# A change to a kernel

A Trainium2 kernel in raw Bass for eight cores. Each change is traced through the code before it is run; then its result is given, and at the end why.

## The inputs

From the reference program:

~~~python
D_MODEL = 1024
BATCH = 4
SEQ = 4096
DEPTH = 1
CONV_DIM = D_MODEL
CONV_GROUPS = 8
CONV_K = 3
MLSTM_HEADS = 4
MLSTM_DQK = 128
MLSTM_DV = 256
MLSTM_DIM = MLSTM_HEADS * MLSTM_DV
CHUNK = 128
D_FF = 2816
N_MOD = 6
EPS = 1e-6
IN_SIZES = (CONV_DIM, CONV_DIM, CONV_DIM,
            MLSTM_HEADS * MLSTM_DQK, MLSTM_HEADS * MLSTM_DQK,
            MLSTM_DIM, MLSTM_DIM, MLSTM_HEADS, MLSTM_HEADS,
            D_MODEL, D_MODEL)
N_IN = 3 * CONV_DIM + 2 * MLSTM_HEADS * MLSTM_DQK + 2 * MLSTM_DIM + 2 * MLSTM_HEADS + 2 * D_MODEL
F_GATE_OFFSET = 3 * CONV_DIM + 2 * MLSTM_HEADS * MLSTM_DQK + 2 * MLSTM_DIM + MLSTM_HEADS
kernel_name = "hybrid_conv_mlstm_adaln_block"
def setup_inputs(seed: int = 0) -> dict:
    key = jax.random.key(seed)
    ks = jax.random.split(key, 20)
    f32 = jnp.float32
    nrm = lambda k, shape, scale: jax.random.normal(k, shape, f32) * scale
    b_in = nrm(ks[6], (DEPTH, N_IN), 0.01)
    f_bias = jnp.linspace(3.0, 6.0, MLSTM_HEADS, dtype=f32)
    b_in = b_in.at[:, F_GATE_OFFSET:F_GATE_OFFSET + MLSTM_HEADS].add(f_bias)
    return {
        "x": nrm(ks[0], (BATCH, SEQ, D_MODEL), 1.0),
        "c": nrm(ks[1], (BATCH, D_MODEL), 1.0),
        "w_ada": nrm(ks[2], (DEPTH, D_MODEL, N_MOD * D_MODEL), 0.5 * D_MODEL ** -0.5),
        "b_ada": nrm(ks[3], (DEPTH, N_MOD * D_MODEL), 0.01),
        "g_norm_mix": 1.0 + nrm(ks[4], (DEPTH, D_MODEL), 0.05),
        "w_in": nrm(ks[5], (DEPTH, D_MODEL, N_IN), D_MODEL ** -0.5),
        "b_in": b_in,
        "conv_mix_w": nrm(ks[7], (DEPTH, CONV_K, CONV_DIM), CONV_K ** -0.5),
        "mlstm_head_g": 1.0 + nrm(ks[8], (DEPTH, MLSTM_HEADS, MLSTM_DV), 0.05),
        "w_proj_conv": nrm(ks[9], (DEPTH, CONV_DIM, D_MODEL), CONV_DIM ** -0.5),
        "w_proj_mlstm": nrm(ks[10], (DEPTH, MLSTM_DIM, D_MODEL), MLSTM_DIM ** -0.5),
        "w_out": nrm(ks[11], (DEPTH, D_MODEL, D_MODEL), D_MODEL ** -0.5),
        "g_norm_ffn": 1.0 + nrm(ks[12], (DEPTH, D_MODEL), 0.05),
        "w_up": nrm(ks[13], (DEPTH, D_MODEL, 2 * D_FF), D_MODEL ** -0.5),
        "conv_ffn_w": nrm(ks[14], (DEPTH, CONV_K, D_FF), CONV_K ** -0.5),
        "w_down": nrm(ks[15], (DEPTH, D_FF, D_MODEL), D_FF ** -0.5),
        "g_final": 1.0 + nrm(ks[16], (D_MODEL,), 0.05),
    }
~~~

## The kernel

This version passes the check below. Parts that the changes do not touch are left out, as marked.

~~~python
import itertools
import numpy as np
import concourse.bass as bass
import concourse.mybir as mybir
from concourse.bass_utils import run_bass_kernel_spmd
from contextlib import ExitStack
F32 = mybir.dt.float32
BF16 = mybir.dt.bfloat16
AF = mybir.ActivationFunctionType
ALU = mybir.AluOpType
AX = mybir.AxisListType
D = 1024
NIN = 8200
DFF = 2816
EPS = 1e-6
O_XIN, O_BG, O_CG, O_Q, O_K, O_V, O_O, O_IG, O_FG, O_GC, O_GM = 0, 1024, 2048, 3072, 3584, 4096, 5120, 6144, 6148, 6152, 7176
NSLOT = 6
NFF = 22
HAL = 4
NPF = 16
PLAST = 124
C0 = 16
NTP = C0 + 1024
PC_B, PC_ADA, PC_GMIX, PC_GFFN, PC_CW, PC_CWF, PC_GH, PC_BG, PC_FLAG, PC_C = 0, 56, 104, 112, 120, 144, 210, 218, 226, 227
NPC = 235
class Res:
    __slots__ = ("name", "w", "r")
    def __init__(self, name):
        self.name = name
        self.w = None
        self.r = {}
def RL(name, n):
    return [Res(f"{name}{i}") for i in range(n)]
class Sched:
    def __init__(self, nc, es):
# ... lines 36 to 45 left out
        self.semobj = dict(self.sem)
# ... lines 47 to 49 left out
    def _deps(self, e, reads, writes, own=False):
        deps = {}
        def add(ev, same_ok):
# ... lines 53 to 68 left out
    def _wait(self, e, deps):
        eng = self.engs[e]
        seen = self.seen[e]
        for k, v in deps.items():
            if seen.get(k, 0) >= v:
                continue
            eng.wait_ge(self.semobj[k], v)
            seen[k] = v
# ... lines 77 to 84 left out
    def op(self, e, fn, reads=(), writes=(), inc=True, own=False):
        self._wait(e, self._deps(e, reads, writes, own))
        ins = fn(self.engs[e])
        if inc:
            ins.then_inc(self.sem[e], 1)
            self.cnt[e] += 1
            self.pending[e] = False
            ev = (e, self.cnt[e])
        else:
            self.pending[e] = True
            ev = (e, self.cnt[e] + 1)
        self._mark(ev, reads, writes)
        return ins
    def dma(self, q, out, in_, reads=(), writes=(), **kw):
        dq = self.dq[q]
        i = dq["next"]
        dq["next"] = (i + 1) % len(dq["sems"])
        deps = self._deps(q, reads, writes)
        if dq["vals"][i] > 0:
            k = (q, i)
            if deps.get(k, 0) < dq["vals"][i]:
                deps[k] = dq["vals"][i]
        self._wait(q, deps)
        ins = self.engs[q].dma_start(out=out, in_=in_, **kw)
        ins.then_inc(dq["sems"][i], 16)
        dq["vals"][i] += 16
        self._mark(((q, i), dq["vals"][i]), reads, writes)
        return ins
    def reuse(self, news, olds):
        for n in news:
            for o in olds:
                if o.w is not None:
                    k, v = o.w
                    if n.r.get(k, 0) < v:
                        n.r[k] = v
                for k, v in o.r.items():
                    if n.r.get(k, 0) < v:
                        n.r[k] = v
    def barrier(self, engines=("pe", "act", "dve"), queues=("sp",)):
# ... lines 124 to 128 left out
        for e in engines:
            self._wait(e, {k: v for k, v in deps.items() if k != e or e in ("act", "dve")})
# ... lines 131 to 134 left out
def _build(plan, rec):
    nc = bass.Bass("TRN2", target_bir_lowering=False)
    dram = lambda name, shape, kind="ExternalInput": nc.dram_tensor(name, list(shape), F32, kind=kind).ap()
    x_d = dram("xin", [4096, D])
    pcol_d = dram("pcol", [128, NPC])
    badar_d = dram("bada_row", [1, 2048])
    brow_d = dram("b_row", [1, 1536])
# ... lines 142 to 152 left out
    with ExitStack() as es:
        S = Sched(nc, es)
        def sb(name, shape, dt=F32):
            return es.enter_context(nc.sbuf_tensor(name, list(shape), dt))
# ... lines 157 to 160 left out
        onesb = sb("onesb", [128, 128], BF16)
        pcol = sb("pcol_t", [128, NPC])
        modc = sb("modc", [128, 48])
        G1 = sb("G1", [128, 8])
# ... lines 165 to 172 left out
        bvbc = sb("bvbc", [128, D], BF16)
# ... lines 174 to 179 left out
        xt = [sb(f"xt{i}", [128, D]) for i in range(2)]
        xnb = [sb(f"xnb{i}", [128, D], BF16) for i in range(4)]
        sqj = sb("sqj", [128, D], BF16)
        stat = sb("stat", [128, 64])
        gmt = {n: sb("gm_" + n, [128, 64]) for n in ("abs", "e", "logf", "alpha", "b", "tmp", "wG", "sold", "dmin", "wGp")}
        gmr = {n: sb("gr_" + n, [1, 72]) for n in ("arow", "grow", "mb", "mp", "sold")}
        acol = sb("gm_acol", [128, 1])
        graw = sb("graw", [128, 16, 8])
        graws = sb("graws", [128, 9, 8])
        psum = es.enter_context(nc.psum_tensor("psum", [128, 8, 512], F32))
# ... lines 190 to 197 left out
        def at(region, o, shape, dt=F32):
            n = 1
            for s_ in shape[1:]:
                n *= s_
            b0 = off[region] + o
            if dt == BF16:
                assert b0 % 4 == 0 and (n * 2) % 4 == 0, (region, o, shape)
                v = flat[0:shape[0], b0 // 4:b0 // 4 + n // 2].bitcast(BF16)
            else:
                v = flat[0:shape[0], b0 // 4:b0 // 4 + n]
            if len(shape) == 3:
                v = v.rearrange("p (a b) -> p a b", b=shape[2])
            elif len(shape) == 4:
                v = v.rearrange("p (a b c) -> p a b c", b=shape[2], c=shape[3])
            return v
        hT = at("A", 0, [128, 8, NTP], BF16)
        sgoT = at("B", 0, [128, 8, NTP], BF16)
        qT = at("C", 0, [128, 4, NTP], BF16)
        kT = at("C", 8320, [128, 4, NTP], BF16)
        zT = at("C", 0, [128, 8, NTP], BF16)
        ktok = at("D", 0, [128, 9, 512], BF16)
        vaug = at("D", 9216, [128, 9, 4, 257], BF16)
        ycT = at("E", 0, [128, 8, NTP], BF16)
        x1 = at("D", 0, [128, 8, D])
        xt += [at("C", i * 4096, [128, D]) for i in range(4)] + [at("A", i * 4096, [128, D]) for i in range(4)]
        xs_t = at("F", 0, [128, NTP])
        u_t = at("F", 4160, [128, NTP + 2])
        t3_t = at("F", 8336, [128, NTP])
        sgf_t = [at("F", 0, [128, NTP]), at("F", 8336, [128, NTP])]
        Sm = [at("F", 12512 + i * 1024, [128, 4, 128], BF16) for i in range(2)]
        Xs = [at("F", 14560, [128, 4, 257])]
        sg_t = [at("F", i * 2080, [128, NTP], BF16) for i in range(2)]
        zc_t = [at("F", 4160 + i * 4160, [128, NTP]) for i in range(2)]
        badabc = at("F", 18688, [128, 512])
        act_t = ([at("B", j * 2080, [128, NTP], BF16) for j in range(8)] + [at("C", j * 2080, [128, NTP], BF16) for j in range(8)]
                 + [at("F", j * 2080, [128, NTP], BF16) for j in range(6)])
        as_t = [at("F", 12480 + i * 4168, [128, NTP + 2]) for i in range(2)]
        t3f_t = [at("E", 16640 - 8320 + i * 4160, [128, NTP]) for i in range(2)]
        xnp = ([at("D", i * 2048, [128, D], BF16) for i in range(13)] + [at("E", i * 2048, [128, D], BF16) for i in range(3)])
        kwp = at("B", 0, [128, 16, 512], BF16)
        hTp = [at("F", i * 8192, [128, 8, 512], BF16) for i in range(2)]
        MT = at("F", 0, [128, 8, 512], BF16)
        nsb = at("F", 16384, [128, 512])
        shn = [at("F", 18432 + i * 2048, [128, 512]) for i in range(2)]
        bkbc = at("E", 3 * 2048, [128, 512], BF16)
# ... lines 243 to 248 stand in the diff
        r_wslot = RL("wslot", NSLOT)
        r_xt = RL("xt", 10)
        r_xnb = RL("xnb", 4)
        r_bank = RL("bank", 8)
        r_const, r_pc, r_mod, r_G1, r_G2, r_scol, r_wgate = (Res(n) for n in ("const", "pc", "mod", "G1", "G2", "scol", "wgate"))
        r_gt1, r_gt2, r_gfin, r_bv, r_bk, r_sqj, r_mc, r_uh, r_ah, r_y = (
# ... lines 255 to 260 stand in the diff
            b = state["bank"]
            while b in state["resv"]:
                b = (b + 1) % 8
            state["bank"] = (b + 1) % 8
            return b
        def next_run4():
            b = state["bank"]
            b = 4 if 0 < b <= 4 else 0
            state["bank"] = (b + 4) % 8
# ... lines 270 to 274 left out
        def spec_src(spec):
            name, t, kc, ncol = spec
            src = {"ada": wada_d, "in": win_d, "pc": wpc_d, "pm": wpm_d, "out": wout_d, "ua": wua_d, "ug": wug_d, "dn": wdn_d}[name]
            return src[:, t:t + kc * ncol]
        W = {"issue": 0, "use": 0, "free": list(range(NSLOT)), "slot_of": {}, "limit": 5}
        def slot_view(i, kc, ncol):
            return wslot[i][:].rearrange("p k n -> p (k n)")[:, 0:kc * ncol].rearrange("p (k n) -> p k n", n=ncol)
        def issue_w(i, spec):
            _, _, kc, ncol = spec
            S.dma("pool", slot_view(i, kc, ncol).rearrange("p k n -> p (k n)"), spec_src(spec), writes=[r_wslot[i]],
                  max_dma_last_dim=8192)
        def pump_w():
            while W["free"] and W["issue"] < min(W["limit"], len(plan)):
                i = W["free"].pop(0)
                issue_w(i, plan[W["issue"]])
                W["slot_of"][W["issue"]] = i
                W["issue"] += 1
        def load_w(name, t, kc=8, ncol=512):
            spec = (name, t, kc, ncol)
            if plan is None:
# ... lines 295 to 299 left out
            pump_w()
            k = W["use"]
            assert plan[k] == spec, (k, plan[k], spec)
            assert k in W["slot_of"], f"weight tile {k} {spec} has no slot"
            W["use"] += 1
            return W["slot_of"][k]
        def free_w(*slots):
            if plan is None:
                return
            for i in slots:
                W["free"].append(i)
            pump_w()
        def allow_w(limit, res):
            if plan is None:
                return
            k, v = res.w
            S._wait("pool", {k: v})
            W["limit"] = limit
            pump_w()
        T = 4096
        IN_X, IN_B, IN_C, IN_Q, IN_K, IN_V, IN_O, IN_GC, IN_GM = (t * T for t in (0, 2, 4, 6, 7, 8, 10, 12, 14))
# ... lines 321 to 334 stand in the diff
        S.op("dve", lambda e: e.memset(mcarry[:], 0.0), writes=[r_mc])
        S.op("dve", lambda e: e.memset(uhalo[:], 0.0), writes=[r_uh])
        S.op("dve", lambda e: e.memset(ahalo[:], 0.0), writes=[r_ah])
        r_graw, r_graws = Res("graw"), Res("graws")
        S.op("dve", lambda e: e.memset(graw[:, :, 0:4], -1e30), writes=[r_graw])
        S.op("dve", lambda e: e.memset(graw[:, :, 4:8], 1e4), writes=[r_graw])
        S.op("dve", lambda e: e.memset(graws[:, :, 0:4], -1e30), writes=[r_graws])
        S.op("dve", lambda e: e.memset(graws[:, :, 4:8], 1e4), writes=[r_graws])
        S.op("act", lambda e: e.activation(out=scol[:], in_=pcol[:, PC_C:PC_C + 8], func=AF.Silu), reads=[r_pc], writes=[r_scol])
        QS = 128.0 ** -0.5
        S.op("dve", lambda e: e.tensor_scalar(out=bqs[:], in0=pcol[:, PC_B + 24:PC_B + 28], scalar1=QS, scalar2=None, op0=ALU.mult),
             reads=[r_pc], writes=[r_pc])
        S.op("dve", lambda e: e.tensor_copy(out=scolbc[:], in_=scol[:].rearrange("p (k o) -> p k o", o=1).to_broadcast([128, 8, 128])),
             reads=[r_scol], writes=[r_scol])
        def ada_cols(n):
            si = load_w("ada", n * T)
            b = next_bank()
            for cb in range(4):
                for k in range(8):
                    S.op("pe", lambda e: e.matmul(psum[:, b, cb:cb + 1], lhsT=wslot[si][:, k, cb * 128:(cb + 1) * 128], rhs=scol[:, k:k + 1],
                                                  start=(k == 0), stop=(k == 7)),
                         reads=[r_scol, r_wslot[si]], writes=[r_bank[b]], inc=(cb == 3 and k == 7))
            S.op("dve", lambda e: e.tensor_tensor(out=modc[:, n * 4:n * 4 + 4], in0=psum[:, b, 0:4], in1=pcol[:, PC_ADA + n * 4:PC_ADA + n * 4 + 4],
                                                  op=ALU.add), reads=[r_bank[b], r_pc], writes=[r_mod])
            free_w(si)
        r_bada = Res("badabc")
        def ada_bcast(n, dst, r_dst, half):
            si = load_w("ada", n * T)
            row0 = half * 512 + (0 if n < 6 else 1024)
            S.dma("sp", badabc, badar_d[:, row0:row0 + 512].partition_broadcast(128), writes=[r_bada])
            b = next_bank()
            for k in range(8):
                S.op("pe", lambda e: e.matmul(psum[:, b, :], lhsT=scolbc[:, k, :], rhs=wslot[si][:, k, :], start=(k == 0), stop=(k == 7)),
                     reads=[r_scol, r_wslot[si]], writes=[r_bank[b]], inc=(k == 7))
            S.op("dve", lambda e: e.tensor_tensor(out=dst[:, half * 512:(half + 1) * 512], in0=psum[:, b, :], in1=badabc, op=ALU.add),
                 reads=[r_bank[b], r_bada], writes=[r_dst])
            free_w(si)
        def gain(dst, r_dst, sc0, g0):
            S.op("dve", lambda e: e.scalar_tensor_tensor(out=dst[:], in0=modc[:, sc0:sc0 + 8], scalar=1.0, in1=pcol[:, g0:g0 + 8],
                                                         op0=ALU.add, op1=ALU.mult), reads=[r_mod, r_pc], writes=[r_dst])
        SH1, SH2 = 0, 24
        def rms_root(src, r_src, p=128):
            ssq, r_ssq = stat_col()
            S.op("act", lambda e: e.activation(out=sqj[0:p, :], in_=src, func=AF.Square, accum_out=ssq[0:p]),
                 reads=r_src, writes=[r_sqj, r_ssq])
            sd, r_sd = stat_col()
            S.op("act", lambda e: e.activation(out=sd[0:p], in_=ssq[0:p], func=AF.Sqrt, scale=1.0 / D, bias=EPS),
                 reads=[r_ssq], writes=[r_sd])
            return sd, r_sd
        def recip(sd, r_sd, p=128):
            rs, r_rs = stat_col()
            S.op("dve", lambda e: e.reciprocal(out=rs[0:p], in_=sd[0:p]), reads=[r_sd], writes=[r_rs])
            return rs[0:p], r_rs
        def rms_rstd(src, r_src, p=128):
            return recip(*rms_root(src, r_src, p), p)
        def norm_parts(src, r_src, dst, r_dst, p=128):
            sd, r_sd = rms_root(src, r_src, p)
            yield
            rs, r_rs = recip(sd, r_sd, p)
            S.op("dve", lambda e: e.tensor_scalar(out=dst, in0=src, scalar1=rs, scalar2=None, op0=ALU.mult),
                 reads=list(r_src) + [r_rs], writes=[r_dst])
        def norm_to(*a):
            for _ in norm_parts(*a):
                pass
        def load_x(row0, p=128, after=()):
            i = state["xt"]
            state["xt"] = 1 - i
            S.dma("sp", xt[i][0:p, :], x_d[row0:row0 + p, :], reads=after, writes=[r_xt[i]])
            return i
        def xproc(row0, p=128, after=()):
# ... lines 405 to 407 left out
            norm_to(xt[i][0:p, :], [r_xt[i]], xnb[j][0:p, :], r_xnb[j], p)
            return j
        def transp(*a):
            for _ in transp_blocks(*a):
                pass
        def transp_mm(tiles, k):
            n = sum(p for _, _, p in tiles)
            b = next_bank()
            c = 0
            for a, r_a, p in tiles:
                S.op("pe", lambda e: e.matmul(psum[:, b, c:c + p], lhsT=a[0:p, k * 128:(k + 1) * 128], rhs=identb[0:p, 0:p], start=True, stop=True),
                     reads=[r_a, r_const], writes=[r_bank[b]], inc=(c + p == n))
                c += p
# ... lines 421 to 427 stand in the diff
                S.op("dve", lambda e: e.tensor_scalar(out=dst[:, k, 0:n], in0=psum[:, b, 0:n], scalar1=G1[:, k:k + 1], scalar2=None, op0=ALU.mult),
                     reads=[r_bank[b], r_G1], writes=[r_dst[k]])
        def transp_blocks(tiles, dst, col0, r_dst, G, r_G, sh0, act_every=2):
            n = sum(p for _, _, p in tiles)
            for k in range(8):
                b = transp_mm(tiles, k)
                if k % act_every == 0:
                    S.op("act", lambda e: e.activation(out=dst[:, k, col0:col0 + n], in_=psum[:, b, 0:n], func=AF.Identity,
                                                       bias=modc[:, sh0 + k:sh0 + k + 1], scale=G[:, k:k + 1]),
                         reads=[r_bank[b], r_G, r_mod], writes=[r_dst[k]])
                else:
                    S.op("dve", lambda e: e.tensor_scalar(out=dst[:, k, col0:col0 + n], in0=psum[:, b, 0:n], scalar1=G[:, k:k + 1],
                                                          scalar2=modc[:, sh0 + k:sh0 + k + 1], op0=ALU.mult, op1=ALU.add),
                         reads=[r_bank[b], r_G, r_mod], writes=[r_dst[k]])
# ... lines 442 to 446 left out
        def proj_blocks(si, wcol0, src, reads_of, tbs, evac, ncol=512, after=None):
            wv = slot_view(si, 8, ncol)
            for (t0, n) in tbs:
                b = next_bank()
                for k in range(8):
                    S.op("pe", lambda e: e.matmul(psum[:, b, 0:n], lhsT=wv[:, k, wcol0:wcol0 + 128], rhs=src[:, k, t0:t0 + n],
                                                  start=(k == 0), stop=(k == 7)),
                         reads=[r_wslot[si]] + reads_of(k, t0, n), writes=[r_bank[b]], inc=(k == 7))
                evac(b, t0, n)
                if after is not None and (t0, n) == tbs[-1]:
# ... lines 457 to 464 left out
        def gate_front(raw, r_raw, nch):
# ... lines 466 to 476 left out
            b0, b1 = next_bank(), next_bank()
# ... lines 478 to 498 left out
        r_wGp = Res("wGp")
# ... lines 500 to 524 left out
        def gates_stage(nch, first):
# ... lines 526 to 529 left out
            for c in range(nch):
                S.op("dve", lambda e: e.tensor_tensor(out=row("mp", c), in0=row("mb", c), in1=row("arow", c), op=ALU.max), reads=[rg], writes=[rg])
                S.op("dve", lambda e: e.tensor_tensor(out=row("mb", c + 1), in0=row("mp", c), in1=row("grow", c), op=ALU.add), reads=[rg], writes=[rg])
                if first and c == 0:
                    S.op("dve", lambda e: e.tensor_scalar(out=row("mb", 1), in0=row("mb", 1), scalar1=pcol[0:1, PC_FLAG:PC_FLAG + 1],
                                                          scalar2=None, op0=ALU.mult), reads=[rg, r_pc], writes=[rg])
# ... lines 536 to 539 left out
            if first:
                S.op("dve", lambda e: e.tensor_scalar(out=row("sold", 1), in0=row("sold", 1), scalar1=pcol[0:1, PC_FLAG:PC_FLAG + 1],
                                                      scalar2=None, op0=ALU.mult), reads=[rg, r_pc], writes=[rg])
# ... lines 543 to 545 left out
            S.op("pe", lambda e: e.matmul(psum[:, b4, 0:ng], lhsT=onesf[0:1, :], rhs=row("mp", 0, nch), start=True, stop=True),
                 reads=[rg, r_const], writes=[r_bank[b4]])
            S.op("pe", lambda e: e.matmul(psum[:, b5, 0:ng], lhsT=onesf[0:1, :], rhs=row("sold", 0, nch), start=True, stop=True),
                 reads=[rg, r_const], writes=[r_bank[b5]])
            S.op("dve", lambda e: e.tensor_tensor(out=gmt["tmp"][:, 0:ng], in0=gmt["alpha"][:, 0:ng], in1=psum[:, b4, 0:ng], op=ALU.subtract),
                 reads=[rg, r_bank[b4]], writes=[rg])
            S.op("dve", lambda e: e.tensor_tensor(out=gmt["b"][:, 0:ng], in0=gmt["b"][:, 0:ng], in1=psum[:, b4, 0:ng], op=ALU.add),
                 reads=[rg, r_bank[b4]], writes=[rg])
            S.op("act", lambda e: e.activation(out=gmt["sold"][:, 0:ng], in_=psum[:, b5, 0:ng], func=AF.Copy), reads=[r_bank[b5]], writes=[r_gout])
            S.op("act", lambda e: e.activation(out=gmt["wG"][:, 0:ng], in_=gmt["tmp"][:, 0:ng], func=AF.Exp), reads=[rg], writes=[r_gout])
            S.op("act", lambda e: e.activation(out=gmt["dmin"][:, 0:ng], in_=gmt["b"][:, 0:ng], func=AF.Exp, scale=-1.0), reads=[rg], writes=[r_gout])
        r_gout = Res("gout")
        def gate_mm(src, r_src, c, cols, p, b):
            for k in range(8):
                S.op("pe", lambda e: e.matmul(psum[0:p, b, c * 8:c * 8 + 8], lhsT=src[:, k, cols:cols + p], rhs=wgate[:, k, :],
                                              start=(k == 0), stop=(k == 7)),
                     reads=[r_src[k], r_wgate], writes=[r_bank[b]], inc=(k == 7))
        def gate_evac(raw, r_raw, b, c0, c1, p):
# ... lines 564 to 573 stand in the diff
                n = XQ["n"]
                i = xbuf[n]
                row0, p = xseq[n]
                S.dma("sp", xt[i][0:p, :], x_d[row0:row0 + p, :], writes=[r_xt[i]])
                XQ["held"][i] = n
                XQ["n"] += 1
        def norm_x(n, dst, r_dst):
# ... lines 581 to 600 stand in the diff
        XN = [0]
        def norm_upto(n):
# ... lines 603 to 619 stand in the diff
        ada_cols(3)
        gain(G1, r_G1, 8, PC_GMIX)
        for k in range(6):
            transp_plain(tiles0, hTp[0], r_hTp[0], k, banks0[k])
        GBK = 7
# ... lines 625 to 631 stand in the diff
            src, r_src = hTp[g % 2], r_hTp[g % 2]
            b = next_bank()
# ... lines 634 to 658 stand in the diff
                ada_cols(0)
                ada_cols(1)
                sh = modc[:, SH1:SH1 + 8]
                S.op("dve", lambda e: e.tensor_copy(out=shhl[:, 0:8], in_=sh), reads=[r_mod], writes=[r_shhl])
                S.op("dve", lambda e: e.tensor_tensor(out=shhl[:, 8:16], in0=sh, in1=shhl[:, 0:8], op=ALU.subtract), reads=[r_mod, r_shhl], writes=[r_shhl])
                S.op("dve", lambda e: e.tensor_copy(out=shbc, in_=shhl[:].rearrange("p (k o) -> p k o", o=1).to_broadcast([128, 16, 128])),
                     reads=[r_shhl], writes=[r_shbc])
            if c == NB - 1:
                b, b1 = next_bank(), next_bank()
# ... lines 668 to 687 stand in the diff
                chunks = [(C0 - HAL, HAL, 2048 - HAL)] + [(C0 + i * 128, 128, 2048 + i * 128) for i in range(8)]
                tbs = [(C0 - HAL, 512), (C0 - HAL + 512, 258), (C0 - HAL + 770, 258)]
                groups = [[0, 1, 2], [3, 4, 5], [6, 7, 8]]
            else:
                chunks = [(C0 + i * 128, 128, 3072 + i * 128) for i in range(8)]
                tbs = [(C0, 512), (C0 + 512, 512)]
                groups = [[0, 1, 2], [3, 4, 5], [6, 7]]
            return chunks, tbs, groups
        LAY = [stage_layout(True), stage_layout(False)]
        def new_h(name, groups):
            return [[Res(f"{name}{g}_{k}") for k in range(8)] for g in range(len(groups))]
        def hit(chunks, t0, n):
            return [c for c, (a, p, _) in enumerate(chunks) if a < t0 + n and t0 < a + p]
        def stage_gates(st, r_h):
            chunks, _, groups = LAY[st]
            b = next_bank()
            for g, cs in enumerate(groups):
                for c in cs:
                    gate_mm(hT, r_h[g], c, chunks[c][0], chunks[c][1], b)
            c0 = 0
            if chunks[0][1] < 128:
                gate_evac(graws, r_graws, b, 0, 1, chunks[0][1])
                c0 = 1
            gate_evac(graws, r_graws, b, c0, len(chunks), 128)
        def run_stage(st, r_h, hooks):
            chunks, tbs, groups = LAY[st]
# ... lines 714 to 722 left out
            r_q = [[Res(f"q{h}_{i}") for i in range(len(tbs))] for h in range(4)]
            r_k = [[Res(f"k{h}_{i}") for i in range(len(tbs))] for h in range(4)]
            r_ktok, r_v = RL("ktok", nch), RL("vaug", nch)
# ... lines 726 to 733 left out
            def evk(h):
                def f(b, t0, n):
                    S.op("act", lambda e: e.activation(out=kT[:, h, t0:t0 + n], in_=psum[:, b, 0:n], func=AF.Identity,
                                                       bias=pcol[:, PC_B + 28 + h:PC_B + 29 + h]),
# ... lines 738 to 769 left out
            def at_K(c):
# ... lines 771 to 775 left out
                for h in range(4):
                    S.op("act", lambda e: e.activation(out=ktok[0:p, c, h * 128:(h + 1) * 128], in_=psum[0:p, b, h * 128:(h + 1) * 128], func=AF.Identity,
                                                       scale=wG[0:p, c * 4 + h:c * 4 + h + 1]), reads=[r_bank[b], r_gout], writes=[r_ktok[c]])
# ... lines 779 to 821 left out
            def at_sq(c, hh):
                j = c % 2
                p = chunks[c][1]
                for h in hh:
                    S.op("act", lambda e: e.activation(out=sqj[0:p, h * 256:(h + 1) * 256], in_=Xs[0][0:p, h, 0:256], func=AF.Square,
                                                       scale=d4[j][0:p, h:h + 1], accum_out=s4[j][0:p, h:h + 1]),
# ... lines 828 to 857 left out
            def unit_o(j):
# ... lines 859 to 861 left out
                def ev(b, t0, n):
                    S.op("act", lambda e: e.activation(out=sgf_t[j % 2][:, t0:t0 + n], in_=psum[:, b, 0:n], func=AF.Sigmoid,
                                                       bias=pcol[:, PC_B + 48 + j:PC_B + 49 + j]), reads=[r_bank[b], r_pc], writes=[r_sgf[j % 2]])
# ... lines 865 to 1010 left out
            def out_chunk(g, c):
                t0, p, row0 = chunks[c]
                halo = p < 128
                dst, r_d = (xt[xi_halo][0:p, :], r_xt[xi_halo]) if halo else (x1v(c), r_x1[c])
# ... lines 1015 to 1135 left out
            for i in range(2):
                for c in main:
                    t0 = chunks[c][0]
                    b = next_bank()
                    for jj in range(NFF):
                        s_ = si_dn[i][jj // 8]
                        wv = slot_view(s_, KS[jj // 8][1], 512)
                        S.op("pe", lambda e: e.matmul(psum[:, b, :], lhsT=act_t[jj][:, t0:t0 + 128], rhs=wv[:, jj % 8, :], start=(jj == 0), stop=(jj == NFF - 1)),
                             reads=[r_act[jj], r_wslot[s_]], writes=[r_bank[b]], inc=(jj == NFF - 1))
                    xv = x1v(c)
                    S.op("dve", lambda e: e.tensor_tensor(out=xv[:, i * 512:(i + 1) * 512], in0=psum[:, b, :], in1=xv[:, i * 512:(i + 1) * 512], op=ALU.add),
                         reads=[r_bank[b], r_x1[c]], writes=[r_x1[c]])
                    if i == 1:
                        rs, r_rs = rms_rstd(xv, [r_x1[c]])
                        S.op("dve", lambda e: e.scalar_tensor_tensor(out=xv, in0=xv, scalar=rs, in1=gfinbc[:], op0=ALU.mult, op1=ALU.mult),
                             reads=[r_x1[c], r_rs, r_gfin], writes=[r_x1[c]])
                        orow = chunks[c][2] - 2048
                        S.dma("sp", y_d[orow:orow + 128, :], xv, reads=[r_x1[c]], writes=[r_y])
                    elif c in main[2:5]:
                        dn_tile(1)
                    if jobs:
                        jobs.pop(0)()
                free_w(*si_dn[i])
            for jb in jobs:
                jb()
            hooks["out"] = {"B": r_act[0:8], "C": r_act[8:16], "F": r_act[16:22] + r_as, "D": r_x1 + r_tf, "E": r_x1 + r_tf}
        sml = [sb(f"sml{i}", [128, 12]) for i in range(2)]
        r_h0 = new_h("h0_", LAY[0][2])
        S.dma("sp", gfinbc[:], gfin_d.partition_broadcast(128), writes=[r_gfin])
        for g in range(3):
# ... lines 1166 to 1174 stand in the diff
        r_h1 = new_h("h1_", LAY[1][2])
        def during_down(olds):
            for g in range(3):
                S.reuse(r_h1[g], olds)
            chunks, _, groups = LAY[1]
            seq, late, held = [], [], []
            asked = [load_x(chunks[0][2], chunks[0][1])]
            def end():
                while held:
                    next(held.pop(0), None)
            for g in range(3):
                tiles = []
                for c in groups[g]:
                    def one(c=c, tiles=tiles):
# ... lines 1189 to 1192 left out
                        tiles.append((xnb[j], r_xnb[j], p))
                        if c + 1 < len(chunks):
                            asked.append(load_x(chunks[c + 1][2], chunks[c + 1][1]))
                        held.append(norm_parts(xt[i][0:p, :], [r_xt[i]], xnb[j][0:p, :], r_xnb[j], p))
# ... lines 1197 to 1199 left out
                late = [lambda g=g, tiles=tiles: transp(tiles, hT, chunks[groups[g][0]][0], r_h1[g], G1, r_G1, SH1)]
            seq.append([end])
            seq.append(late)
            return [lambda fs=fs: [f_() for f_ in fs] for fs in seq]
        hooks0["during_down"] = during_down
        gen = run_stage(0, r_h0, hooks0)
        _, evq, evk, rd_h, ones_v, vproj = next(gen)
        tbs0 = LAY[0][1]
        si_q = load_w("in", IN_Q)
# ... lines 1209 to 1214 stand in the diff
                                                  in1=gmt["wGp"][0:p, c * 4:c * 4 + 4].rearrange("p (h o) -> p h o", o=1).to_broadcast([p, 4, 128]), op=ALU.mult),
                 reads=[r_kwp[c], r_wGp], writes=[r_kwp[c]])
        r_MT, r_nsb, r_shn = RL("MT", 8), Res("nsb"), RL("shn", 2)
        S.reuse(r_MT + [r_nsb] + r_shn, [r for i in range(2) for r in r_hTp[i]] + [r_shbc])
        passes = [[(0, None), (1, 0), (2, 1), (3, 2), (4, 3)], [(5, 4), (6, 5), (7, 6), (0, 7)]]
        for pi, accs in enumerate(passes):
# ... lines 1221 to 1231 stand in the diff
                S.op("act", lambda e: e.activation(out=sn, in_=nsb, func=AF.Identity, scale=modc[:, SH1 + fb:SH1 + fb + 1]), reads=[r_nsb, r_mod], writes=[r_sn])
                S.op("dve", lambda e: e.scalar_tensor_tensor(out=MT[:, fb, :], in0=psum[:, b, :], scalar=G1[:, fb:fb + 1], in1=sn, op0=ALU.mult, op1=ALU.add),
                     reads=[r_bank[b], r_G1, r_sn], writes=[r_MT[fb]])
        state["bank"] = 1
        hooks0["F"] = r_MT + [r_nsb] + r_shn
        def unit_state():
            si_v0, si_v1 = cur_v
            b = next_bank()
            for h in range(4):
                S.op("pe", lambda e: e.matmul(psum[:, b, h:h + 1], lhsT=nsb[0:1, h * 128:(h + 1) * 128], rhs=onesf[0:1, 0:1], start=True, stop=True),
                     reads=[r_nsb, r_const], writes=[r_bank[b]], inc=(h == 3))
            S.op("dve", lambda e: e.tensor_copy(out=C32[:, :, 256:257], in_=psum[:, b, 0:4].rearrange("p (h o) -> p h o", o=1)),
                 reads=[r_bank[b]], writes=r_C32)
            for h in range(4):
                b = next_bank()
                si = cur_v[h // 2]
                for fb in range(8):
                    S.op("pe", lambda e: e.matmul(psum[:, b, 0:256], lhsT=MT[:, fb, h * 128:(h + 1) * 128], rhs=wslot[si][:, fb, (h % 2) * 256:(h % 2) * 256 + 256],
                                                  start=(fb == 0), stop=(fb == 7)),
                         reads=[r_MT[fb], r_wslot[si]], writes=[r_bank[b]], inc=(fb == 7))
                S.op("dve", lambda e: e.scalar_tensor_tensor(out=C32[:, h, 0:256], in0=bvbc[:, h * 256:(h + 1) * 256], scalar=C32[:, h, 256:257],
                                                             in1=psum[:, b, 0:256], op0=ALU.mult, op1=ALU.add),
                     reads=[r_bank[b], r_bv, r_C32[h]], writes=[r_C32[h]])
        cur_v = [load_w("in", IN_V), load_w("in", IN_V + T)]
        ones_v()
        units = [(lambda h=h: proj(si_k, h * 128, hT, rd_h, tbs0, evk(h))) for h in range(2, 4)]
# ... lines 1258 to 1261 left out
        hooks1 = dict(hooks0["out"])
# ... lines 1263 to 1265 left out
        tbs1 = LAY[1][1]
        si_q, si_k = load_w("in", IN_Q), load_w("in", IN_K)
        units = [(lambda h=h: proj(si_q, h * 128, hT, rd_h, tbs1, evq(h))) for h in range(4)]
        units += [(lambda h=h: proj(si_k, h * 128, hT, rd_h, tbs1, evk(h))) for h in range(4)]
# ... lines 1270 to 1321 left out
    for core in range(8):
# ... lines 1323 to 1340 left out
    for core in range(8):
# ... lines 1342 to 1344 left out
~~~

## The check

Each version is built for the chip and then run in the instruction-level simulator with its race detector on. The run must end, and the outputs must be finite and agree with the reference within bounds. A version can fail by a data race, a semaphore race, a deadlock, NaN or inf, wrong values, a read of memory that it has not written, or a refusal by the build. The simulator fills memory that was never written with NaN and refuses most reads of bytes that still belong to an earlier tile. The race detector takes semaphore waits and drains, with what follows from them, as order. Queue order serves between TensorE's matmuls and transposes, except in the row-tile case below; on another engine it does not order a compute instruction's write after an earlier compute instruction's read, whatever the distance. It also counts as data races, when nothing orders them, two engines on one PSUM bank and 32-partition quadrant, reads included; two matmuls from different row tiles of one tiling mode into one bank and quadrant; and two Pool instructions in which different Q7 cores both read or both write the same 16 partitions, the cores being counted from each operand's start partition. A wait on an engine's compute instruction covers its earlier compute instructions. Most reads of SBUF or PSUM bytes last written under another tensor's name are refused, padding included.

## Change 1, to the kernel above

~~~diff
--- before.py
+++ after.py
@@ -243,6 +243,8 @@
         bksh = at("E", 7168, [128, 512], BF16)
         shbc = at("F", 16384, [128, 16, 128], BF16)
         gsh_t = sb("gsh", [128, 8])
+        ssqP, sdP, rsP = (sb(n, [128, NPF]) for n in ("ssqP", "sdP", "rsP"))
+        sdb = at("F", 16384, [128, NPF, 128], BF16)
         gsh = gsh_t[:]
         shhl = sb("shhl", [128, 16], BF16)
         xfr = [at("E", 8192 + i * 2048, [128, D], BF16) for i in range(4)]
@@ -255,6 +257,7 @@
             Res(n) for n in ("gt1", "gt2", "gfin", "bv", "bk", "sqj", "mc", "uh", "ah", "y"))
         r_C32, r_Cb = RL("C32_", 4), RL("Cb_", 4)
         r_stat = RL("stat", 64)
+        r_sq, r_sdP, r_rsP = RL("ssqP", 4), RL("sdP", 4), RL("rsP", 4)
         r_bksh, r_shbc, r_gsh, r_shhl = Res("bksh"), Res("shbc"), Res("gsh"), Res("shhl")
         state = {"bank": 0, "xt": 0, "xnb": 0, "stat": 0, "slot": 0, "resv": set()}
         def next_bank():
@@ -321,14 +324,26 @@
         S.dma("sp", pcol[:], pcol_d, writes=[r_pc])
         S.dma("pool", wgate[:].rearrange("p k n -> p (k n)"), wg_d, writes=[r_wgate])
         S.dma("pool", bkbc, brow_d[:, 0:512].partition_broadcast(128), writes=[r_bk])
-        if plan is not None:
-            pump_w()
+        r_xnp, r_kwp = RL("xnp", NPF), RL("kwp", NPF)
+        psize = lambda c: PLAST if c == NPF - 1 else 128
+        def ask_prefix(c0, c1, limit):
+            for c in range(c0, c1):
+                S.dma("pool", xnp[c][0:psize(c), :], x_d[c * 128:c * 128 + psize(c), :], writes=[r_xnp[c]])
+            if plan is not None:
+                W["limit"] = limit
+                pump_w()
+        ask_prefix(0, 4, 2)
         S.op("pool", lambda e: e.memset(identf[:], 1.0), writes=[r_const])
         S.op("pool", lambda e: e.affine_select(out=identf[:], in_=identf[:], pattern=[[-1, 128]], compare_op=ALU.is_equal,
                                                fill=0.0, base=0, channel_multiplier=1), reads=[r_const], writes=[r_const])
         S.op("pool", lambda e: e.memset(maskf[:], 1.0), writes=[r_const])
         S.op("pool", lambda e: e.affine_select(out=maskf[:], in_=maskf[:], pattern=[[1, 128]], compare_op=ALU.is_ge,
                                                fill=0.0, base=0, channel_multiplier=-1), reads=[r_const], writes=[r_const])
+        ask_prefix(4, 4, 3)
+        ask_prefix(4, 8, 5)
+        ask_prefix(8, 16, 6)
+        S.dma("pool", bvbc[:], brow_d[:, 512:1536].partition_broadcast(128), writes=[r_bv])
+        S.op("dve", lambda e: e.memset(ssqP[:], 1.0), writes=r_sq)
         S.op("dve", lambda e: e.memset(onesf[:], 1.0), writes=[r_const])
         S.op("dve", lambda e: e.memset(onesb[:], 1.0), writes=[r_const])
         S.op("dve", lambda e: e.tensor_copy(out=identb[:], in_=identf[:]), reads=[r_const], writes=[r_const])
@@ -421,7 +436,7 @@
             return b
         def transp_plain(tiles, dst, r_dst, k, b):
             n = sum(p for _, _, p in tiles)
-            if k % 4 == 0:
+            if k % 2 == 0:
                 S.op("act", lambda e: e.activation(out=dst[:, k, 0:n], in_=psum[:, b, 0:n], func=AF.Identity, scale=G1[:, k:k + 1]),
                      reads=[r_bank[b], r_G1], writes=[r_dst[k]])
             else:
@@ -564,10 +579,9 @@
             S.op("dve", lambda e: e.tensor_tensor(out=raw[0:p, c0:c1, :], in0=psum[0:p, b, c0 * 8:c1 * 8].rearrange("p (c g) -> p c g", g=8),
                                                   in1=pcol[0:p, PC_BG:PC_BG + 8].rearrange("p (o g) -> p o g", o=1).to_broadcast([p, c1 - c0, 8]),
                                                   op=ALU.add), reads=[r_bank[b], r_pc], writes=[r_raw])
-        r_xnp, r_kwp = RL("xnp", NPF), RL("kwp", NPF)
         r_hTp = [[Res(f"hTp{i}_{k}") for k in range(8)] for i in range(2)]
-        xseq = [(c * 128, PLAST if c == NPF - 1 else 128) for c in range(NPF)] + [(2048 - HAL, HAL)] + [(2048 + i * 128, 128) for i in range(8)]
-        xbuf = [n % 10 for n in range(NPF)] + [n % 6 for n in range(9)]
+        xseq = [(2048 - HAL, HAL)] + [(2048 + i * 128, 128) for i in range(8)]
+        xbuf = [n % 6 for n in range(9)]
         XQ = {"n": 0, "held": {}}
         def ask_x(upto=len(xseq)):
             while XQ["n"] < min(upto, len(xseq)) and xbuf[XQ["n"]] not in XQ["held"]:
@@ -581,20 +595,13 @@
             i = xbuf[n]
             assert XQ["held"][i] == n
             p = xseq[n][1]
-            src = xt[i][0:p, :]
-            sd, r_sd = rms_root(src, [r_xt[i]], p)
-            rs, r_rs = recip(sd, r_sd, p)
-            S.op("pool", lambda e: e.tensor_scalar(out=dst[0:p, :], in0=src, scalar1=rs, scalar2=None, op0=ALU.mult),
-                 reads=[r_xt[i], r_rs], writes=[r_dst])
+            norm_to(xt[i][0:p, :], [r_xt[i]], dst[0:p, :], r_dst, p)
             del XQ["held"][i]
             ask_x()
         front_tiles = []
         r_xfr = RL("xfr", 4)
         def x_tile(n):
-            if n < NPF:
-                norm_x(n, xnp[n], r_xnp[n])
-                return
-            f = n - NPF
+            f = n
             t_, r_ = (xnb[f], r_xnb[f]) if f < 4 else (xfr[f - 4], r_xfr[f - 4]) if f < 8 else (xnb[0], r_xnb[0])
             front_tiles.append((t_, r_, xseq[n][1]))
             norm_x(n, t_, r_)
@@ -603,17 +610,17 @@
             while XN[0] < n:
                 x_tile(XN[0])
                 XN[0] += 1
-        S.dma("pool", bvbc[:], brow_d[:, 512:1536].partition_broadcast(128), writes=[r_bv])
-        def sp_after(k):
-            if plan is not None:
-                k_, v_ = r_wslot[W["slot_of"][k]].w
-                S._wait("sp", {k_: v_})
-        ask_x(4)
-        sp_after(2)
-        ask_x(8)
-        sp_after(4)
-        ask_x()
-        norm_upto(4)
+        def sumsq(g):
+            for c in range(g * 4, g * 4 + 4):
+                p = psize(c)
+                if r_sqj.w is not None:
+                    S._wait("act", dict([r_sqj.w]))
+                S.op("act", lambda e: e.activation(out=sqj[0:p, :], in_=xnp[c][0:p, :], func=AF.Square, accum_out=ssqP[0:p, c:c + 1]),
+                     reads=[r_xnp[c]], writes=[r_sqj, r_sq[g]])
+            S.op("act", lambda e: e.activation(out=sdP[:, g * 4:g * 4 + 4], in_=ssqP[:, g * 4:g * 4 + 4], func=AF.Sqrt, scale=1.0 / D, bias=EPS),
+                 reads=[r_sq[g]], writes=[r_sdP[g]])
+            S.op("dve", lambda e: e.reciprocal(out=rsP[:, g * 4:g * 4 + 4], in_=sdP[:, g * 4:g * 4 + 4]), reads=[r_sdP[g]], writes=[r_rsP[g]])
+        sumsq(0)
         tiles0 = [(xnp[c], r_xnp[c], 128) for c in range(4)]
         banks0 = [transp_mm(tiles0, k) for k in range(6)]
         ada_cols(2)
@@ -625,7 +632,9 @@
         state["resv"] = {GBK}
         si_k = load_w("in", IN_K)
         def tgroup(g):
-            transp([(xnp[c], r_xnp[c], PLAST if c == NPF - 1 else 128) for c in range(g * 4, g * 4 + 4)], hTp[g % 2], 0, r_hTp[g % 2], G1, r_G1, SH1, 4)
+            tiles = [(xnp[c], r_xnp[c], psize(c)) for c in range(g * 4, g * 4 + 4)]
+            for k in range(8):
+                transp_plain(tiles, hTp[g % 2], r_hTp[g % 2], k, transp_mm(tiles, k))
         def kproj(c):
             g, o = c // 4, (c % 4) * 128
             p = PLAST if c == NPF - 1 else 128
@@ -634,25 +643,22 @@
             for k in range(8):
                 S.op("pe", lambda e: e.matmul(psum[0:p, b, :], lhsT=src[:, k, o:o + p], rhs=wslot[si_k][:, k, :], start=(k == 0), stop=(k == 7)),
                      reads=[r_src[k], r_wslot[si_k]], writes=[r_bank[b]], inc=(k == 7))
+            rs = rsP[0:p, c:c + 1]
             if c < NB:
-                S.op("dve", lambda e: e.tensor_copy(out=kwp[0:p, c, :], in_=psum[0:p, b, :]), reads=[r_bank[b]], writes=[r_kwp[c]])
+                S.op("dve", lambda e: e.tensor_scalar(out=kwp[0:p, c, :], in0=psum[0:p, b, :], scalar1=rs, scalar2=None, op0=ALU.mult),
+                     reads=[r_bank[b], r_rsP[g]], writes=[r_kwp[c]])
             else:
-                bt, r_bt = (bksh, r_bksh) if c < 8 else (bkbc, r_bk)
-                S.op("dve", lambda e: e.tensor_tensor(out=kwp[0:p, c, :], in0=psum[0:p, b, :], in1=bt[0:p, :], op=ALU.add),
-                     reads=[r_bank[b], r_bt], writes=[r_kwp[c]])
+                S.op("dve", lambda e: e.scalar_tensor_tensor(out=kwp[0:p, c, :], in0=psum[0:p, b, :], scalar=rs, in1=bksh[0:p, :], op0=ALU.mult, op1=ALU.add),
+                     reads=[r_bank[b], r_rsP[g], r_bksh], writes=[r_kwp[c]])
             gate_mm(src, r_src, c, o, p, GBK)
         for k in (6, 7):
             transp_plain(tiles0, hTp[0], r_hTp[0], k, transp_mm(tiles0, k))
         NB = 6
         for c in range(NPF):
-            norm_upto((5, 6, 7, 8, 9, 10, 11, 12, 14, 16, 18, 20, 21, 22, 23, 24)[c])
-            if c == 9:
-                allow_w(6, r_xt[xbuf[15]])
-            if c == 3:
-                tiles1 = [(xnp[i], r_xnp[i], 128) for i in range(4, 8)]
-                for k in range(8):
-                    transp_plain(tiles1, hTp[1], r_hTp[1], k, transp_mm(tiles1, k))
-            if c in (7, 11):
+            norm_upto((0, 0, 0, 0, 0, 0, 0, 0, 0, 1, 2, 3, 4, 5, 6, 7)[c])
+            if c % 4 == 1 and c < 12:
+                sumsq(c // 4 + 1)
+            if c in (3, 7, 11):
                 tgroup(c // 4 + 1)
             kproj(c)
             if c == 3:
@@ -668,20 +674,25 @@
                 for i in range(16):
                     S.op("pe", lambda e: e.matmul(psum[:, b, :], lhsT=shbc[:, i, :], rhs=wslot[si_k][:, i % 8, :], start=(i == 0), stop=(i == 15)),
                          reads=[r_shbc, r_wslot[si_k]], writes=[r_bank[b]], inc=(i == 15))
+                S._wait("sp", dict([r_xnp[9].w]))
+                ask_x()
                 for i in range(16):
                     S.op("pe", lambda e: e.matmul(psum[:, b1, 0:8], lhsT=shbc[:, i, :], rhs=wgate[:, i % 8, :], start=(i == 0), stop=(i == 15)),
                          reads=[r_shbc, r_wgate], writes=[r_bank[b1]], inc=(i == 15))
                 S.op("dve", lambda e: e.tensor_tensor(out=bksh, in0=psum[:, b, :], in1=bkbc, op=ALU.add), reads=[r_bank[b], r_bk], writes=[r_bksh])
-                S.op("act", lambda e: e.activation(out=gsh, in_=psum[:, b1, 0:8], func=AF.Copy), reads=[r_bank[b1]], writes=[r_gsh])
+                S.op("dve", lambda e: e.tensor_tensor(out=gsh, in0=psum[:, b1, 0:8], in1=pcol[:, PC_BG:PC_BG + 8], op=ALU.add), reads=[r_bank[b1], r_pc], writes=[r_gsh])
             if c in (8, 9, 10):
                 i = (c - 8) * 2
                 S.op("dve", lambda e: e.tensor_tensor(out=kwp[:, i:i + 2, :], in0=kwp[:, i:i + 2, :],
                                                       in1=bksh.rearrange("p (o n) -> p o n", o=1).to_broadcast([128, 2, 512]), op=ALU.add),
                      reads=[r_kwp[i], r_kwp[i + 1], r_bksh], writes=[r_kwp[i], r_kwp[i + 1]])
-        gate_evac(graw, r_graw, GBK, 0, NPF - 1, 128)
-        S.op("dve", lambda e: e.tensor_tensor(out=graw[:, 0:8, :], in0=graw[:, 0:8, :], in1=gsh.rearrange("p (o g) -> p o g", o=1).to_broadcast([128, 8, 8]),
-                                              op=ALU.add), reads=[r_graw, r_gsh], writes=[r_graw])
-        gate_evac(graw, r_graw, GBK, NPF - 1, NPF, PLAST)
+        for c0, c1, p in ((0, NPF - 1, 128), (NPF - 1, NPF, PLAST)):
+            gv = graw[0:p, c0:c1, :]
+            S.op("dve", lambda e: e.tensor_tensor(out=gv, in0=psum[0:p, GBK, c0 * 8:c1 * 8].rearrange("p (c g) -> p c g", g=8),
+                                                  in1=rsP[0:p, c0:c1].rearrange("p (c o) -> p c o", o=1).to_broadcast([p, c1 - c0, 8]), op=ALU.mult),
+                 reads=[r_bank[GBK]] + r_rsP, writes=[r_graw])
+            S.op("dve", lambda e: e.tensor_tensor(out=gv, in0=gv, in1=gsh[0:p].rearrange("p (o g) -> p o g", o=1).to_broadcast([p, c1 - c0, 8]), op=ALU.add),
+                 reads=[r_graw, r_gsh], writes=[r_graw])
         state["resv"] = set()
         def stage_layout(first):
             if first:
@@ -1166,9 +1177,9 @@
             S.reuse(r_h0[g], r_xt[6:10])
         for g in range(3):
             tiles = front_tiles[g * 3:g * 3 + 3]
-            transp(tiles, hT, LAY[0][0][g * 3][0], r_h0[g], G1, r_G1, SH1, 4)
-            norm_upto(NPF + 9)
-        allow_w(1 << 30, r_xt[xbuf[NPF + 8]])
+            transp(tiles, hT, LAY[0][0][g * 3][0], r_h0[g], G1, r_G1, SH1, 3)
+            norm_upto(9)
+        allow_w(1 << 30, r_xt[xbuf[8]])
         stage_gates(0, r_h0)
         r_pre = r_xnp + r_kwp + [r_bk]
         hooks0 = {"B": r_kwp, "C": r_xt[2:6], "D": r_xnp, "E": r_xnp + [r_bk, r_bksh] + r_xfr, "F": [r for i in range(2) for r in r_hTp[i]]}
@@ -1209,6 +1220,12 @@
         interleave(gates_prefix(NPF), [(lambda h=h: proj(si_q, h * 128, hT, rd_h, tbs0, evq(h))) for h in range(4)]
                    + [(lambda h=h: proj(si_k, h * 128, hT, rd_h, tbs0, evk(h))) for h in range(2)])
         free_w(si_q)
+        r_sdb = Res("sdb")
+        S.reuse([r_sdb], [r_shbc])
+        S.op("dve", lambda e: e.tensor_copy(out=sdb, in_=sdP[:].rearrange("p (c o) -> p c o", o=1).to_broadcast([128, NPF, 128])), reads=r_sdP, writes=[r_sdb])
+        wv_ = gmt["wGp"][:, 0:NPF * 4].rearrange("p (c h) -> p c h", h=4)
+        S.op("dve", lambda e: e.tensor_tensor(out=wv_, in0=wv_, in1=rsP[:].rearrange("p (c o) -> p c o", o=1).to_broadcast([128, NPF, 4]), op=ALU.mult),
+             reads=[r_wGp] + r_rsP, writes=[r_wGp])
         for c in range(NPF):
             p = PLAST if c == NPF - 1 else 128
             S.op("dve", lambda e: e.tensor_tensor(out=kwp[0:p, c, :].rearrange("p (h d) -> p h d", h=4), in0=kwp[0:p, c, :].rearrange("p (h d) -> p h d", h=4),
@@ -1221,11 +1238,12 @@
             for c in range(NPF):
                 p = PLAST if c == NPF - 1 else 128
                 for b, fb in accs:
-                    lhs = onesb[0:p, :] if fb is None else xnp[c][0:p, fb * 128:(fb + 1) * 128]
+                    lhs = sdb[0:p, c, :] if fb is None else xnp[c][0:p, fb * 128:(fb + 1) * 128]
                     S.op("pe", lambda e: e.matmul(psum[:, b, :], lhsT=lhs, rhs=kwp[0:p, c, :], start=(c == 0), stop=(c == NPF - 1)),
-                         reads=[r_kwp[c], r_const if fb is None else r_xnp[c]], writes=[r_bank[b]], inc=(c == NPF - 1))
+                         reads=[r_kwp[c], r_sdb if fb is None else r_xnp[c]], writes=[r_bank[b]], inc=(c == NPF - 1))
             for b, fb in accs:
                 if fb is None:
+                    S.reuse([r_nsb] + r_shn, [r_sdb])
                     S.op("act", lambda e: e.activation(out=nsb, in_=psum[:, b, :], func=AF.Copy), reads=[r_bank[b]], writes=[r_nsb])
                     continue
                 sn, r_sn = shn[fb % 2], r_shn[fb % 2]
~~~

### Trace

1. Hunks in order.
- New fp32 tiles `ssqP, sdP, rsP` [128,16]; view `sdb` bf16 [128,16,128] at F 16384.
- Trackers `r_sq, r_sdP, r_rsP`, four each.
- `ask_prefix`: pool DMAs of raw x into `xnp[0..15]`; weight limits 2, 3, 5, 6; `bvbc` DMA moved; DVE memset of `ssqP`.
- `transp_plain`: ACT on even k.
- `xseq`, `xbuf` reduced to nine front tiles, `xt[0..5]`.
- `norm_x` uses `norm_to` (DVE); prefix branch of `x_tile` removed.
- `sumsq(g)` added; `sp_after` and early `ask_x` removed.
- `tgroup` unshifted; `kproj` scales by `rsP`; new `norm_upto` table.
- c = 5: SP wait on `r_xnp[9].w`, `ask_x()`; `gsh` on DVE from bank b1.
- `graw` evacuation from bank 7 rewritten.
- Front `transp` with `act_every` 3; indices shifted by NPF.
- `sdb` copy, `wGp` scaling; `lhs = sdb`; reuse of `nsb`, `shn`.

2. Prefix DMAs. Source fp32, destination bf16, queue `"pool"`. The Trainium skill, "DMA: Bandwidth & Descriptors", allows a cast only on GpSimd-issued DMAs, which these are. Rows: c = 0 reads 0..127, c = 15 reads 1920..2043, and the halo starts at 2044. Bytes: `xnp[0..12]` at D 0..26624, `xnp[13..15]` at E 0..6144, `bkbc` 6144..7168, `bksh` 7168..8192, `xfr` from 8192. Nothing overlaps. Can two in-flight DMAs share a semaphore? `S.dma` adds `deps[k] = dq["vals"][i]` before reusing one, so Pool waits for the earlier full count first.

3. Weights. Uses run ada2, ada3, IN_K, ada0, ada1, plan indices 0..4. Limits 2, 3, 5, 6 issue indices 0-1, 2, 3-4, 5 into six free slots. The limit stays 6 until `allow_w(1 << 30, r_xt[xbuf[8]])`; `xbuf[8] = 2`, and `r_xt[2].w` is set by then. `assert k in W["slot_of"]` holds for each printed load. Pool's startup waits are on DMAs and its own instructions, so no cycle forms.

4. `sumsq`. `memset(ssqP, 1.0)` has `writes=r_sq`, and each Square writes `r_sq[g]`, so ACT follows the DVE memset. Chunk 15 writes partitions 0..123; 124..127 of column 15 keep 1.0, so the full-height Sqrt reads written, finite data. Is `sqj` overwritten unordered on ACT? `S._wait("act", dict([r_sqj.w]))` waits on the previous Square's increment. For a following `rms_root` Square, the Sqrt with `reads=[r_sq[g]]` has already waited for the group's last Square; that wait also covers the three earlier columns. The body of `_deps` is left out. Timing: groups run at start, c = 1, 5, 9, and are first read by `kproj` at c = 0, 4, 8, 12 with `r_rsP[g]` listed.

5. Transposes. `banks0` holds six banks, each evacuated by one engine; `tgroup` pairs `transp_mm` with one reader per bank. At c = 7 `tgroup(2)` overwrites `hTp[0]` with `writes=[r_dst[k]]`, behind the PE reads of `kproj(0..3)` and `gate_mm` marked on `r_src[k]`. Group 3 writes 508 columns; `kproj(15)` reads 384..507. In range.

6. Key values. `hTp` = G1·xᵀ for all groups, so k = rs·(xG1·Wk) + sh·Wk + bk. For c = 0..5 the scale is applied first and `bksh` is added at c = 8, 9, 10 to pairs (0,1), (2,3), (4,5). For c = 6..15 `bksh` is added directly; it is written at c = 5 and `r_bksh` is read. No chunk gets the shift twice, since `transp` with SH1 is gone from `tgroup`. Operands: one PSUM tensor input, an fp32 [p,1] pointer scalar, `bksh` from partition 0. Legal.

7. Gates. `gsh` = sh·Wg + bg, DVE alone on bank b1. `graw` = psum·rs, then + `gsh`, for chunks 0..14 on 128 partitions and chunk 15 on 124, columns 120..127 of bank 7. `reads=[r_bank[GBK]]` waits for the last `gate_mm`. The bias enters once. Against the early `graw` memsets on DVE: the `shhl` subtract at c = 3 reads DVE's own later write, and that wait covers the memsets. Partitions 124..127 of chunk 15 keep their memset values.

8. Front tiles. At c = 5, SP waits on key `("pool", i)` at the value of `xnp[9]`'s DMA. Could another increment meet it? A later DMA on that semaphore is issued only after Pool has seen that value, by step 2. `ask_x()` loads n = 0..5 and stops at held `xt[0]`. `norm_x(0)` comes at c = 9, releases `xt[0]` and asks n = 6; its DMA has `writes=[r_xt[0]]` behind the ACT and DVE reads. The loop ends at `norm_upto(7)`, tiles 0..6. After group 0's `transp`, `norm_upto(9)` adds f = 7 into `xfr[3]` and f = 8 into `xnb[0]`, whose write follows the PE reads on `r_xnb[0]`. Group 2 slices tiles 6..8, all present. The removed Pool multiply carried only waits for its own operands; `sp_after` only paced loads. Region A no longer holds x tiles, so `reuse(r_h0[g], r_xt[6:10])` has nothing to carry.

9. `sdb` occupies 16·128·2 = 4096 bytes, F 16384..20480, the bytes of `shbc`, later of `nsb` (16384..18432) and `shn[0]` (18432..20480). The write follows `S.reuse([r_sdb], [r_shbc])`, which carries the PE reads at c = 5. Can `nsb` overwrite it while PE still reads? In pass 0 all matmuls are traced first; the c = 15 matmul with `fb is None` increments, and `S.reuse([r_nsb] + r_shn, [r_sdb])` precedes the ACT copy and the `sn` writes. Pass 1 has no `sdb` read. `hooks0["F"]` inherits those events through `r_nsb` and `r_shn`. `badabc` (18688..20736) overlaps too; the call sites of `ada_bcast` are left out.

10. State values. `wGp` is multiplied by rs, so kw' = k·w·rs. Then Σ xᵀ·kw' = Σ (x·rs)ᵀ·k·w, as before, and Σ sd·kw' = Σ k·w. Rounding sd to bf16 adds about 2⁻⁹ relative per token, the size of the roundings already in `kwp`. An all-zero row gives sd = 1e-3 and rs = 1000, finite. The scaling reads all 128 partitions by 64 columns of `wGp` under `r_wGp`; its writer in `gates_prefix` is left out. The `kwp` multiply reads `r_wGp` and so follows the scaling.

11. Space grows by 192 bytes per partition; the total cannot be formed.

12. Weighing. Every new cross-engine access has a tracked wait, the arithmetic reproduces the earlier quantities, and no operand breaks an engine rule. The riskiest new access is ACT's write of `nsb` and `shn[0]` over `sdb` after PE's reads, closed by `S.reuse([r_nsb] + r_shn, [r_sdb])`. Remaining doubt lies in unprinted lines: the extent of the `wGp` write and the timing of `badabc`. The version is expected to pass.

Verdict before the run: it passes the check (chance of passing: 80 in 100).

### Result

The version passed the check. It also gave the right result on a Trainium2 chip.

## Why change 1 passed

A near version failed with a data race:

~~~text
RaceCondition: Single-core race (core 0)
WRITE(sqj) without proper synchronization with prior op WRITE(sqj) which is Activation instruction #2, but this WRITE is only synchronized with Activation instructions through #0.
Prior Instruction I-111 : ACT Activation out=[dt.bfloat16@sqj_set:[[1024, 128], [1, 1024]], dt.float32@ssqP_set:[[16, 128], [1, 1]]] in=[dt.bfloat16@arena_set+24960:[[58416, 128], [1, 1024]], 0, 1, 0] func=ActivationFunctionType.Square  update:S[s_act]++1
[cut]
~~~

From that version to this one:

~~~diff
--- before.py
+++ after.py
@@ -614,4 +614,6 @@
             for c in range(g * 4, g * 4 + 4):
                 p = psize(c)
+                if r_sqj.w is not None:
+                    S._wait("act", dict([r_sqj.w]))
                 S.op("act", lambda e: e.activation(out=sqj[0:p, :], in_=xnp[c][0:p, :], func=AF.Square, accum_out=ssqP[0:p, c:c + 1]),
                      reads=[r_xnp[c]], writes=[r_sqj, r_sq[g]])
~~~

The tightest place is the loop in `sumsq`: four ACT Squares in a row all write the same scratch `sqj`, and each reads only its own `xnp[c]`. Issue order on the ACT queue does not order these writes for the detector; by the check's stated rule, a semaphore wait does, and a wait on a compute instruction covers that engine's earlier compute instructions. `S._wait("act", dict([r_sqj.w]))` makes each Square wait on the previous one's increment.

The near version lacks those two lines. Its message says a write of `sqj` is synchronized with Activation instructions only "through #0", while the prior writer I-111, a Square with outputs `sqj` and `ssqP`, is #2. The later instruction is cut from the message; it is likely the next Square of `sumsq(0)`. So listing `r_sqj` under `writes` alone gave no wait.

The Square in `rms_root` writes `sqj` too and needed no such line: its Sqrt has `reads=[r_ssq]`, and that read's wait, which the left-out body of `_deps` must give, covers the Square before the next one issues. In `sumsq` the Sqrt comes only after all four.

No printed line reads `sqj`, so the near version's race likely spoils no value; no chip run of it is shown.

The trace in hindsight. The forecast was right. Step 4 decided it: it asked whether `sqj` is overwritten unordered on ACT and closed that with `S._wait("act", dict([r_sqj.w]))`, the line the near version lacks. Step 12 ranked the `nsb` write over `sdb` as riskiest instead; no run tests that one's removal.

Resting on left-out lines: step 4 (Sqrt's wait, body of `_deps`), step 7 (same-engine wait covering the `graw` memsets), step 9 (`ada_bcast` call sites), step 10 (writer of `wGp`), step 11 (space). The pass settles these for the check: `badabc` timing, the extent of the `wGp` write and the space total caused no failure. The chip run separately gave right values.

To carry over. When a change puts several ACT instructions back to back that write the same bytes of a discarded output tile such as `sqj`, check that a semaphore wait or an explicit drain stands between successive writes. A wait that used to come from a dependent read after each write is lost once that read is batched to the end of the group.
